# A change to a kernel

A Trainium2 kernel in Tile for eight cores. Each change is traced through the code before it is run; then its result is given, and at the end why.

## The inputs

From the reference program:

~~~python
D_MODEL = 1024
BATCH = 1
SEQ = 1024
DEPTH = 1
HEAD_DIM = 64
NSA_HEADS = 4
NSA_KV_HEADS = 1
NSA_GROUP = NSA_HEADS // NSA_KV_HEADS
CMP_BLOCK = 32
CMP_STRIDE = 16
SEL_BLOCK = 32
SEL_TOPK = 4
WINDOW = 512
FORCE_SCORE = 1.0e4
S5_WIDTH = 256
S5_GROUP = 16
S5_GROUPS = S5_WIDTH // S5_GROUP
S5_STATE = 64
SB_HEADS = 4
D_FF = 2048
CONV_WIDTH = 3
Q_BLOCK = 128
NORM_EPS = 1e-6
NEG_INF = -1e30
N_BRANCHES = 3
NSA_Q = NSA_HEADS * HEAD_DIM
NSA_KV = NSA_KV_HEADS * HEAD_DIM
SB_WIDTH = SB_HEADS * HEAD_DIM
OFF_NSA_Q = 0
OFF_CMP = OFF_NSA_Q + NSA_Q
OFF_SEL = OFF_CMP + 2 * NSA_KV
OFF_WIN = OFF_SEL + 2 * NSA_KV
OFF_NSA_G = OFF_WIN + 2 * NSA_KV
OFF_S5 = OFF_NSA_G + NSA_HEADS * 3
OFF_SB = OFF_S5 + S5_WIDTH
OFF_MG = OFF_SB + 3 * SB_WIDTH
IN_COLS = OFF_MG + N_BRANCHES * D_MODEL
kernel_name = 'hybrid_nsa_s5_stickbreak_convffn'
~~~

The reference program's inputs, by name, type and shape, before any split over the cores:

~~~text
x: bfloat16 [1, 1024, 1024]
norm_mix: bfloat16 [1, 1024]
w_in: bfloat16 [1, 1024, 4748]
nsa_q_gain: bfloat16 [1, 64]
nsa_k_gain: bfloat16 [1, 3, 64]
cmp_pe: bfloat16 [1, 32, 64]
cmp_wk: bfloat16 [1, 1, 32, 64, 64]
cmp_wv: bfloat16 [1, 1, 32, 64, 64]
s5_a_re: bfloat16 [1, 16, 64]
s5_a_im: bfloat16 [1, 16, 64]
s5_log_dt: bfloat16 [1, 16]
s5_b_re: bfloat16 [1, 16, 64, 16]
s5_b_im: bfloat16 [1, 16, 64, 16]
s5_c_re: bfloat16 [1, 16, 16, 64]
s5_c_im: bfloat16 [1, 16, 16, 64]
s5_d: bfloat16 [1, 16, 16]
s5_w_glu: bfloat16 [1, 256, 256]
w_br_nsa: bfloat16 [1, 256, 1024]
w_br_s5: bfloat16 [1, 256, 1024]
w_br_sb: bfloat16 [1, 256, 1024]
w_out: bfloat16 [1, 1024, 1024]
norm_ffn: bfloat16 [1, 1024]
w_up: bfloat16 [1, 1024, 4096]
conv_w: bfloat16 [1, 3, 4096]
conv_b: bfloat16 [1, 4096]
w_down: bfloat16 [1, 2048, 1024]
~~~

## The kernel

This version passes the check below. Parts that the changes do not touch are left out, as marked.

~~~python
import math
import numpy as np
import ml_dtypes
import concourse.bass as bass
import concourse.tile as tile
from concourse.libnrt import (PhysicalAddress, crosses_d2d, dma_engine_bitmask_d2d, dma_engine_full_bitmask,
                              logical_to_physical_core_id)
from concourse import mybir
from concourse.kernels.custom_comms.mesh import tile_mesh_alltoall_device
F32 = mybir.dt.float32
BF = mybir.dt.bfloat16
AF = mybir.ActivationFunctionType
OP = mybir.AluOpType
AX = mybir.AxisListType
NEG = -1e30
GROUPS = [list(range(8))]
MAGIC = 12582912.0
EPS = 1e-6
SLOPES = [2.0 ** (-2.0 * (i + 1)) for i in range(4)]
PAY = 102
def input_shard_spec():
    g = (None, ("core_a", "core_b", "hbm"), None)
    g4 = (None, ("core_a", "core_b", "hbm"), None, None)
    return {
        "s5_a_re": g, "s5_a_im": g, "s5_log_dt": (None, ("core_a", "core_b", "hbm")),
        "s5_b_re": g4, "s5_b_im": g4, "s5_c_re": g4, "s5_c_im": g4, "s5_d": g,
    }
# ... lines 28 to 95 left out
def kernel(tc, ins, outs):
    nc = tc.nc
    V, S, G, T = nc.vector, nc.scalar, nc.gpsimd, nc.tensor
# ... lines 99 to 109 left out
    with ExitStack() as es:
        cp = es.enter_context(tc.tile_pool(name="const", bufs=1))
        wst = es.enter_context(tc.tile_pool(name="wst", bufs=5))
        pp = es.enter_context(tc.tile_pool(name="psum", bufs=7, space=bass.MemoryType.PSUM))
        pacc = es.enter_context(tc.tile_pool(name="pacc", bufs=1, space=bass.MemoryType.PSUM))
        def chunk(shape, name):
            return wst.tile(shape, BF, name=name, tag="w")
        def ps(shape, dt=F32, name="ps"):
            return pp.tile(shape, dt, name=name, tag="ps")
        cur = {}
        KEEP = {"cb", "ptf", "gT", "cwT", "hTw", "epst", "onef", "xo", "xh", "Gt", "send", "recv", "oaT"}
        def c1(shape, dt=F32, name=None, tag=None):
            return (cp if name in KEEP else cur["c"]).tile(shape, dt, name=name, **({"tag": tag} if tag else {}))
        def w1(shape, dt=F32, name=None, bufs=None):
            return cur["w"].tile(shape, dt, name=name, tag=name, **({"bufs": bufs} if bufs else {}))
        done = set()
        def need(*names):
            while not all(n in done for n in names):
                yield
        def weave(*gens):
            gens = [g if isinstance(g, tuple) else (g, 1) for g in gens]
            while gens:
                for e in list(gens):
                    for _ in range(e[1]):
                        if next(e[0], gens) is gens:
                            gens.remove(e)
                            break
        pending, loaded = [], []
        def after(later, earlier, sync=False):
            tc.add_manual_dep(later.ins, earlier.ins.name, mybir.DependencyInfo(
                mybir.DependencyClass.Sync if sync else mybir.DependencyClass.NoSync, mybir.DependencyReason.DATA), reason="order")
        def act(out, in_, func, **kw):
            i = S.activation(out, in_, func, **kw)
            after(i, loaded[-1])
            pending.append(i)
        def table(set_name):
            ld = S.preload_act_table_set(set_name)
            for i in pending + loaded[-1:]:
                after(ld, i)
            pending.clear()
            loaded.append(ld)
        mix = ExitStack()
        cur["c"] = mix.enter_context(tc.tile_pool(name="mix", bufs=1))
        cur["w"] = mix.enter_context(tc.tile_pool(name="mixw", bufs=2))
        x = ins["x"]
        wr = ins["w_in"][0].rearrange("(k p) c -> p k c", p=128)
        cb = c1([128, cbc.shape[1]], BF, "cb")
        cf = c1([128, cfc.shape[1]], F32, "cf")
# ... lines 158 to 163 left out
        s5cn = c1([32, 2, 64], BF, "s5cn")
        g3 = c1([128, 4, 64], BF, "g3")
        ptf = c1([128, ptab.shape[2]], F32, "ptf")
        ptb = c1([128, 256], BF, "ptb")
# ... lines 168 to 170 left out
        A = c1([128, 512], BF, "sbA")
        G.memset(A[:], 0.0)
        pf = pacc.tile([128, 512], F32, name="pf", tag="acc")
        def keep_warm(n, tile):
            for _ in range(n):
                T.matmul(tile[:], A[:, 0:128], A[:], start=True, stop=True)
        keep_warm(8, pf)
        table("natural_log_exp_and_others")
        nc.sync.dma_start(out=cb[:, 0:128], in_=d_cb[:, 0:128])
        nc.sync.dma_start(out=xo[:], in_=x[0, bass.ds(128 * pid, 128), :])
        nc.sync.dma_start(out=xh[:], in_=x[0, bass.ds(xrow, 2), :])
        S.dma_start(out=nrm[0:8, :], in_=ins["norm_mix"][0].rearrange("(k p) -> k p", p=128))
        S.dma_start(out=nrm[8:16, :], in_=ins["norm_ffn"][0].rearrange("(k p) -> k p", p=128))
        nc.sync.dma_start(out=wA[:, :, 0:320], in_=wr[:, :, 0:320])
        nc.sync.dma_start(out=wA[:, :, 320:652], in_=wr[:, :, 320:652])
        nc.sync.dma_start(out=cf[:], in_=d_cf[:, :])
        nc.sync.dma_start(out=wB[:, :, 0:512], in_=wr[:, :, 652:1164])
        nc.sync.dma_start(out=wB[:, :, 512:1024], in_=wr[:, :, 1164:1676])
        S.dma_start(out=g3[:, 0, :], in_=ins["nsa_q_gain"][0:1, :].to_broadcast([128, 64]))
        S.dma_start(out=g3[:, 1:4, :].rearrange("p j d -> p (j d)"),
                    in_=ins["nsa_k_gain"][0].rearrange("j d -> (j d)").unsqueeze(0).to_broadcast([128, 192]))
        S.dma_start(out=s5p[:, 0:1], in_=ins["s5_a_re"][0].rearrange("g p -> (g p)").unsqueeze(1))
        S.dma_start(out=s5p[:, 1:2], in_=ins["s5_a_im"][0].rearrange("g p -> (g p)").unsqueeze(1))
        for g in range(2):
            S.dma_start(out=s5p[64 * g:64 * g + 64, 2:3], in_=ins["s5_log_dt"][0:1, g:g + 1].to_broadcast([64, 1]))
        ident = cb[:, 0:128]
        ident4 = ident.unsqueeze(1).to_broadcast([128, 4, 128])
# ... lines 198 to 201 left out
        identf = cf[:, 0:128]
        G.dma_start(out=s5b[:, 0, :], in_=ins["s5_b_re"][0].rearrange("g p c -> (g p) c"))
        G.dma_start(out=s5b[:, 1, :], in_=ins["s5_b_im"][0].rearrange("g p c -> (g p) c"))
        G.dma_start(out=s5cn[:, 0, :], in_=ins["s5_c_re"][0].rearrange("g c p -> (g c) p"))
        G.dma_start(out=s5cn[:, 1, :], in_=ins["s5_c_im"][0].rearrange("g c p -> (g c) p"))
        for t_ in range(4):
            G.dma_start(out=s5d[32 * t_:32 * t_ + 32, :], in_=ins["s5_d"][0].rearrange("g c -> (g c)").unsqueeze(1))
        cbias = ptf[:, 0:256].rearrange("p (h n) -> p h n", h=4)
        cok, selV, selC, selX, hmask = ptf[:, 256:320], ptf[:, 320:352], ptf[:, 352:384], ptf[:, 384:416], ptf[:, 416:546]
# ... lines 211 to 215 left out
        Qwin = c1([128, 512], BF, "Qwin")
        wk2 = c1([128, 32, 64], BF, "wk2")
        wv2 = c1([128, 16, 64], BF, "wv2")
        pe3 = c1([16, 128], BF, "pe3")
# ... lines 220 to 227 left out
        def part(*shape):
            n = math.prod(shape)
            off[0] += n
            v = front[:, off[0] - n:off[0]]
            names = "abcd"[:len(shape)]
            return v.rearrange("p (" + " ".join(names) + ") -> p " + " ".join(names), **dict(zip(names, shape)))
        sab, mine, nat, qk, hg, hlo = part(8, 256), part(4, 128), part(3, 128), part(2, 256), part(8, 130), part(8, 128)
        un = front[:, off[0]:off[0] + 256]
        G.memset(sab[:], 0.0)
        VV = c1([128, 12, 2, 65], BF, "VV")
        VVl = c1([128, 5, 2, 65], BF, "VVl")
        def rsq(out, in_, scale, p=128):
            act(out, in_, AF.Ln, bias=epst[0:p, :], scale=scale)
            act(out, out, AF.Exp, scale=-0.5)
        gT = c1([128, 16], F32, "gT")
        cwT = c1([128, 128], F32, "cwT")
        peT = c1([64, 32], BF, "peT")
        gq = c1([128, 3, 64], F32, "gq")
        peT3 = c1([128, 16], BF, "peT3")
        hTw = c1([128, 8, 130], BF, "hTw")
        U = c1([128, 256], BF, "U")
        shared = {}
        gb = gT[:, 0:8].unsqueeze(2)
        p_ = ps([128, 16], BF)
# ... lines 252 to 254 left out
        rs = c1([128, 2], F32, "rs")
        jk = w1([128, 1024], BF, "sbe")
        S.activation(jk[:], xo[:], AF.Square, accum_out=ss[:, 0:1])
        xt = [ps([128, 4, 128], BF) for _ in range(2)]
# ... lines 259 to 263 left out
        for j in range(2):
            k4 = slice(4 * j, 4 * j + 4)
            xf = w1([128, 4, 128], F32, "kct")
            V.tensor_tensor(xf[:], xt[j][:], gT[:, k4].unsqueeze(2).to_broadcast([128, 4, 128]), OP.mult)
            S.copy(hg[:, k4, 2:130], xf[:])
            V.tensor_tensor(hlo[:, k4], xf[:], hg[:, k4, 2:130], OP.subtract)
        V.tensor_tensor(hg[:, :, 0:2], xt2[:], gb.to_broadcast([128, 8, 2]), OP.mult)
        jk = w1([128, 1024], BF, "sbe")
        S.activation(jk[0:2, :], xh[:], AF.Square, accum_out=ss[0:2, 1:2])
        rsq(rs[:, 0:1], ss[:, 0:1], 1.0 / 1024)
        rsq(rs[0:2, 1:2], ss[0:2, 1:2], 1.0 / 1024, p=2)
        r1 = rs[:, 0:1]
        def tok(lhs_w, w0, w1_, lo=False):
            p_ = ps([128, w1_ - w0])
            for k in range(8):
                T.matmul(p_[:], hg[:, k, 2:130], lhs_w[:, k, w0:w1_], start=k == 0, stop=k == 7 and not lo)
            if lo:
                for k in range(8):
                    T.matmul(p_[:], hlo[:, k], lhs_w[:, k, w0:w1_], start=False, stop=k == 7)
            return p_
        qf = c1([128, 268], F32, "qf")
        keep_warm(4, pf)
        p1 = tok(wA, 0, 320, True)
        kcf = c1([128, 64], F32, "kcf")
        V.tensor_scalar(kcf[:], p1[:, 256:320], r1, None, OP.mult)
        V.tensor_copy(nat[:, 0, 0:64], kcf[:])
        V.tensor_tensor(nat[:, 0, 64:128], kcf[:], nat[:, 0, 0:64], OP.subtract)
        p2 = tok(wA, 320, 652)
        kv = p2[:, 64:320].rearrange("p (a b d) -> p a b d", a=2, b=2)
        kf = c1([128, 2, 64], F32, "kf")
        V.tensor_scalar(kf[:], kv[:, :, 0], r1, None, OP.mult)
        k2s = c1([128, 2], F32, "k2s")
        for i in range(2):
            jk2 = w1([128, 64], F32, "jk2", bufs=1)
            V.scalar_tensor_tensor(jk2[:], kf[:, i], 1.0, kf[:, i], OP.mult, OP.mult, accum_out=k2s[:, i:i + 1])
        rsq(k2s[:], k2s[:], 1.0 / 64)
        S.activation(nat[:, 2].rearrange("p (a d) -> p a d", a=2), p2[:, 0:64].unsqueeze(1).to_broadcast([128, 2, 64]), AF.Copy, scale=r1)
        S.activation(mine[:, 3].rearrange("p (a d) -> p a d", a=2), kv[:, :, 1], AF.Copy, scale=r1)
        V.tensor_tensor(nat[:, 1].rearrange("p (a d) -> p a d", a=2), kf[:], k2s[:].unsqueeze(2).to_broadcast([128, 2, 64]), OP.mult)
        p_ = ps([128, 3, 128], BF)
# ... lines 304 to 320 left out
            T.transpose(pq_[:, h], qk[:, 0, 64 * h:64 * h + 64], ident)
        for h in range(4):
            T.transpose(pk_[:, h], qk[:, 1, 64 * h:64 * h + 64], ident)
        S.activation(sab[:, :, 0:64].rearrange("p (h q) d -> p h q d", q=2),
                     p4[:, 256:512].rearrange("p (h d) -> p h d", h=4).unsqueeze(2).to_broadcast([128, 4, 2, 64]), AF.Copy, scale=r1)
        for q_ in range(2):
            V.tensor_copy(sab[0:64].rearrange("p (h q) f -> p h q f", q=2)[:, :, q_, 192:256],
                          pq_[:].rearrange("p h (i q) -> p h i q", q=2)[:, :, :, q_])
        sent2 = V.tensor_copy(sab[0:64].rearrange("p (h q) f -> p h q f", q=2)[:, :, :, 64:192],
                              pk_[:].unsqueeze(2).to_broadcast([64, 4, 2, 128]))
        V.tensor_scalar(qf[:, 0:256], p1[:, 0:256], r1, None, OP.mult)
        V.tensor_scalar(qf[:, 256:268], p2[:, 320:332], r1, None, OP.mult)
        done.add("q")
        held = []
        def hold(behind, **kw):
            held.append(nc.sync.dma_start(**kw))
            after(held[-1], behind, sync=True)
        hold(sent1, out=wk2[0:64], in_=ins["cmp_wk"][0, 0].rearrange("l d e -> d l e"))
        nc.sync.dma_start(out=pe2[:], in_=ins["cmp_pe"][0])
        nc.sync.dma_start(out=pe3[:], in_=ins["cmp_pe"][0].rearrange("(a b) d -> a (b d)", b=2))
        nc.sync.dma_start(out=wv2[:], in_=ins["cmp_wv"][0, 0].rearrange("(a b) d e -> (b d) a e", b=2))
        hold(sent2, out=cb[:, 128:], in_=d_cb[:, 128:])
        nc.sync.dma_start(out=ptb[:], in_=d_pbt[bass.ds(pid, 1), :, :].rearrange("o p f -> (o p) f"))
        nc.sync.dma_start(out=ptf[:], in_=d_ptab[bass.ds(pid, 1), :, :].rearrange("o p f -> (o p) f"))
        nc.sync.dma_start(out=Qwin[0:64, :], in_=d_qw[:, :])
        nc.sync.dma_start(out=KWl[0:64, :], in_=d_paug[bass.ds(pid, 1), :, :].rearrange("o p f -> (o p) f"))
        nc.sync.dma_start(out=Ksel[64:128, :], in_=d_ks[:, :])
        nc.sync.dma_start(out=Qsel[64:128, :], in_=d_qs[:, :])
        wmg = []
        for b in range(3):
            t = chunk([128, 8, 1024], f"wmg{b}")
            nc.sync.dma_start(out=t[:], in_=wr[:, :, 1676 + 1024 * b:2700 + 1024 * b])
            wmg.append(t)
            if b == 0:
                nc.sync.dma_start(out=cwn[0:96, :], in_=ins["conv_w"][0].rearrange("k (m p) -> (k m) p", p=128))
                nc.sync.dma_start(out=cwn[96:128, :], in_=ins["conv_b"][0].rearrange("(m p) -> m p", p=128))
        wbrg = chunk([128, 8, 1024], "wbr")
        wbr = wbrg[:, 0:6].rearrange("p (b k) c -> p b k c", b=3)
        wglu = wbrg[:, 6:8].rearrange("p a (b e) -> p (a b) e", e=256)
        for t_ in range(4):
            nc.sync.dma_start(out=wglu[32 * t_:32 * t_ + 32], in_=ins["s5_w_glu"][0].rearrange("(r c) e -> c r e", c=32))
        for b, nme in enumerate(("w_br_nsa", "w_br_s5", "w_br_sb")):
            nc.sync.dma_start(out=wbr[:, b], in_=ins[nme][0].rearrange("(k p) c -> p k c", p=128))
        wup = []
        wupr = ins["w_up"][0].rearrange("(k p) (v c) -> p k v c", p=128, v=2)
        KC2 = c1([128, 8, 128], BF, "KC2")
        KB = c1([128, 8, 128], BF, "KB")
        VCU = c1([128, 8, 128], BF, "VCU")
        VB = c1([128, 8, 128], BF, "VB")
        rab = c1([128, 8, 256], BF, "rab")
        ag = [KC2, KB, VCU, VB]
        with tc.collective(replica_groups=GROUPS, shared_outs=[t[:] for t in ag] + [rab[:]], sems=2) as cc:
            n1 = sum(cc.remote_dma_broadcast_einops(t[:], mine[:, i], remote_sem=cc.sems[0], repeat="R p f -> S p R f") for i, t in enumerate(ag))
# ... lines 374 to 381 left out
        are, aim = sf[:, 0:1], sf[:, 1:2]
        ph = c1([128, 2, 262], F32, "ph")
        sinT, cosT = ph[:, 0], ph[:, 1]
        E = c1([128, 5], F32, "E")
        PR = c1([128, 5], F32, "PR")
        PI = c1([128, 5], F32, "PI")
# ... lines 388 to 390 left out
        D = c1([128, 2, 5, 16], F32, "D")
        W = c1([128, 2, 4, 16], F32, "W")
        t5 = c1([128, 4, 5, 16], F32, "t5")
        CA = c1([128, 2, 8, 2, 16], BF, "CA")
        BP = c1([128, 2, 7, 2, 16], BF, "BP")
        WX = c1([128, 2, 4, 2, 16], BF, "WX")
# ... lines 397 to 400 left out
        def s5_small():
# ... lines 402 to 413 left out
            for i in range(2):
                rr = w1([128, 262], F32, "f512", bufs=1)
                V.tensor_scalar(rr[:], ph[:, i], MAGIC, MAGIC, OP.add, OP.subtract)
                V.tensor_tensor(ph[:, i], ph[:, i], rr[:], OP.subtract)
# ... lines 418 to 447 left out
            def products(vr, vi, n):
                sh = [128, n, 16]
                a = lambda v: v[:, 0:n].unsqueeze(2).to_broadcast(sh)
                b = lambda v: v.unsqueeze(1).to_broadcast(sh)
                for j, (u_, v_) in enumerate(((PR, vr), (PI, vi), (PR, vi), (PI, vr))):
                    G.tensor_tensor(t5[:, j, 0:n], a(u_), b(v_), OP.mult)
# ... lines 454 to 471 left out
        def s5_setup():
            yield from need("s5s")
            yield
            W1 = c1([128, 2, 128], BF, "W1")
            p_ = ps([128, 2, 128], BF)
            for i in range(2):
                T.transpose(p_[:, i], WX[:, i].rearrange("p t g c -> p (t g c)"), ident)
            V.tensor_copy(W1[:], p_[:])
            yield
            CAf = CA[:].rearrange("p i t g c -> p i (t g c)")
            BPf = BP[:].rearrange("p i t g c -> p i (t g c)")
            p_ = ps([128, 128])
            for t_ in range(4):
                for i in range(2):
                    o = 32 * (3 - t_)
                    T.matmul(p_[:], BPf[:, i, o:o + 128], CAf[:, i, o:o + 128], start=t_ == 0 and i == 0, stop=t_ == 3 and i == 1)
            dv = c1([128, 1], F32, "dv")
            G.tensor_copy(dv[:], s5d[:])
            TP = c1([128, 128], BF, "TP")
            V.scalar_tensor_tensor(TP[:], identf, dv[:], p_[:], OP.mult, OP.add)
            shared.update(W1=W1, CAf=CAf, TP=TP)
            done.add("s5p")
        ppe = c1([64, 2], F32, "ppe")
        Vsb = c1([128, 8, 2, 64], BF, "Vsb")
        gts = c1([128, 4, 3], F32, "gts")
        def prep():
            V.tensor_copy(wk2[64:128], wk2[0:64])
            p_ = ps([128, 48], BF)
            T.transpose(p_[0:64, 0:32], pe2[:], ident[0:32, 0:32])
            T.transpose(p_[:, 32:48], pe3[:], ident[0:16, 0:16])
            S.copy(peT[:], p_[0:64, 0:32])
            S.copy(peT3[:], p_[:, 32:48])
            yield
            p_ = ps([64, 2])
            for l in range(32):
                T.matmul(p_[:, 0:1], wk2[0:64, l], peT[:, l:l + 1], start=l == 0, stop=l == 31)
            for a in range(16):
                T.matmul(p_[:, 1:2], wv2[:, a], peT3[:, a:a + 1], start=a == 0, stop=a == 15)
            V.tensor_copy(ppe[:], p_[:])
            done.add("pe")
            yield
            p_ = ps([128, 130])
            T.matmul(p_[:, 2:130], rs[:, 0:1].to_broadcast([128, 128]), identf, start=True, stop=True)
            T.matmul(p_[:, 0:2], rs[0:2, 1:2].to_broadcast([2, 128]), identf[0:2, 0:2], start=True, stop=True)
            Rw = c1([128, 130], F32, "Rw")
            V.tensor_copy(Rw[:], p_[:])
            V.tensor_tensor(hTw[:], hg[:], Rw[:].unsqueeze(1).to_broadcast([128, 8, 130]), OP.mult)
            done.add("win")
        def gathered():
            V.tensor_copy(Ksel[0:64, :], KB[0:64].rearrange("p r t -> p (r t)"))
            V.tensor_copy(Kwin[64:128, 512:1536], KB[64:128].rearrange("p r t -> p (r t)"))
            V.tensor_copy(KWl[64:128, :], Kwin[64:128, bass.ds(128 * pid, 640)])
            done.add("kc")
            done.add("K")
            S.copy(VV[:, 4:12, :, 0:64], VB[:].rearrange("p r (b d) -> p r b d", b=2))
            G.tensor_copy(VVl[:], VV[:, bass.ds(pid, 5)])
            yield
            S.copy(Vsb[:], rab[:, :, 0:64].unsqueeze(2).to_broadcast([128, 8, 2, 64]))
            done.add("sb")
            done.add("V0")
            shared["pta"] = c1([128, 16, 512], BF, "pta", tag="hT")
            done.add("V")
            vf = VCU[:].rearrange("p r t -> p (r t)")
            V.tensor_copy(vf[64:128, 0:1023], vf[0:64, 1:1024])
            for t_ in range(4):
                V.tensor_copy(U[32 * t_:32 * t_ + 32].rearrange("p (r j) -> p r j", r=8),
                              rab[64:96, :, 64:192].rearrange("p r (j t) -> p r j t", t=4)[:, :, :, t_])
            done.add("U")
# ... lines 540 to 544 left out
        def branch(Q, rowp, natural, own, ownmask, ttiles, vsrc, gi, nm):
            mx = c1([128, 4, 3], F32, "mx" + nm)
            ns = len(natural)
            for h in range(4):
                for i, (rhs, m) in enumerate(natural):
                    p_ = ps([128, 512])
                    if m is not None:
                        T.matmul(p_[:, 0:128], ident, m, start=True, stop=False, skip_group_check=True)
                    T.matmul(p_[:], Q[:, 128 * h:128 * h + 128], rhs, start=m is None, stop=True, skip_group_check=True)
                    V.tensor_reduce(mx[:, h, i:i + 1], p_[:], AX.X, OP.max)
                    yield
            p_ = ps([128, 4, 128])
            for h in range(4):
                T.matmul(p_[:, h], Q[:, 128 * h:128 * h + 128], own, start=True, stop=False)
                T.matmul(p_[:, h], ident, ownmask, start=False, stop=True)
            V.tensor_reduce(mx[:, :, ns:ns + 1].rearrange("p h o -> p (h o)"), p_[:], AX.X, OP.max)
            done.add(nm + "max")
            yield
            m4 = c1([128, 4], F32, "m4" + nm)
            V.tensor_reduce(m4[:], mx[:, :, 0:ns + 1], AX.X, OP.max, negate=True)
            dg = w1([128, 4, 128], BF, "dg", bufs=1)
            V.tensor_tensor(dg[:], ident.unsqueeze(1).to_broadcast([128, 4, 128]), m4[:].unsqueeze(2).to_broadcast([128, 4, 128]), OP.mult)
            yield
            p_ = ps([1, 512])
            T.matmul(p_[:], ones[:, 0:1], dg[:].rearrange("p h q -> p (h q)"), start=True, stop=True)
            V.tensor_copy(Q[rowp:rowp + 1, :], p_[:])
            yield
            yield from need("V")
            pts = []
            pta = shared["pta"][:, 0:5] if nm == "w" else shared["pta"][:, 5:14]
            for i, (lhs, m) in enumerate(ttiles):
                p_ = ps([128, 512])
                T.matmul(p_[:], lhs, Q[:], start=True, stop=m is None)
                if m is not None:
                    T.matmul(p_[:], m, ident4, start=False, stop=True)
                pt = pta[:, i]
                act(pt, p_[:], AF.Exp)
                pts.append(pt)
                yield
            po = ps([128, 4, 65])
            for i, pt in enumerate(pts):
                for h in range(4):
                    T.matmul(po[:, h], pt[:, 128 * h:128 * h + 128], vsrc[i], start=i == 0 and h == 0, stop=i == len(pts) - 1 and h == 3,
                             skip_group_check=True)
            yield
            rd = c1([128, 4], F32, "rd" + nm)
            V.reciprocal(rd[:].unsqueeze(2), po[:, :, 64:65])
            V.tensor_tensor(rd[:], rd[:], gts[:, :, gi], OP.mult)
            ob = w1([128, 4, 64], F32, "t256", bufs=1)
            V.tensor_tensor(ob[:], po[:, :, 0:64], rd[:].unsqueeze(2).to_broadcast([128, 4, 64]), OP.mult)
            shared["ob" + nm] = ob
            if nm == "w":
                yield from need("oacc")
                V.tensor_tensor(oacc[:], oacc[:], ob[:], OP.add)
        def nsa_q():
            yield from need("q")
            pq = qf
            for j in range(3):
                after(V.tensor_tensor(gq[:, j], g3[:, 0], g3[:, 1 + j], OP.mult), sent2)
            V.tensor_scalar(gq[:], gq[:], 0.125, None, OP.mult)
            qsq = w1([128, 256], F32, "t256", bufs=1)
            S.activation(qsq[:], pq[:, 0:256], AF.Square)
            qss = c1([128, 4], F32, "qss")
            V.tensor_reduce(qss[:], qsq[:].rearrange("p (h d) -> p h d", h=4), AX.X, OP.add)
            rsq(qss[:], qss[:], 1.0 / 64)
            yield
            qn = c1([128, 4, 64], F32, "qn")
            V.tensor_tensor(qn[:], pq[:, 0:256].rearrange("p (h d) -> p h d", h=4), qss[:].unsqueeze(2).to_broadcast([128, 4, 64]), OP.mult)
            V.tensor_scalar(gts[:].rearrange("p a b -> p (a b)"), pq[:, 256:268], -1.0, 80.0, OP.mult, OP.min)
            act(gts[:], gts[:], AF.Exp)
            q3 = c1([128, 4, 2, 64], BF, "q3", tag="t6")
            qc = c1([128, 4, 64], F32, "qc", tag="t5")
            bc4 = lambda j: gq[:, j:j + 1].to_broadcast([128, 4, 64])
            V.tensor_tensor(qc[:], qn[:], bc4(0), OP.mult)
            G.tensor_tensor(q3[:, :, 1], qn[:], bc4(2), OP.mult)
            G.tensor_tensor(q3[:, :, 0], qn[:], bc4(1), OP.mult)
            yield
            QC = c1([64, 512], F32, "QC")
            p_ = ps([64, 512])
            for h in range(4):
                T.transpose(p_[:, 128 * h:128 * h + 128], qc[:, h], identf)
            S.copy(QC[:], p_[:])
            shared["QC"] = QC
            G.tensor_scalar(gts[:], gts[:], 1.0, None, OP.add)
            V.reciprocal(gts[:], gts[:])
            yield
            p_ = ps([128, 512], BF)
            for h in range(4):
                T.transpose(p_[:, 128 * h:128 * h + 128], q3[:, h].rearrange("p a d -> p (a d)"), ident)
            V.tensor_copy(Qwin[64:128, :], p_[64:128, :])
            V.tensor_copy(Qsel[0:64, :], p_[0:64, :])
            done.add("Q")
        def nsa_c():
            yield from need("kc", "pe")
            kcr = KC2[:].rearrange("p r (n b) -> p b (r n)", b=16)
            vcr = VCU[:].rearrange("p r (n b) -> p b (r n)", b=16)
            pk = ps([64, 64])
            for l in range(32):
                T.matmul(pk[:, 0:63], wk2[:, l], kcr[:, l % 16, l // 16:l // 16 + 63], start=l == 0, stop=l == 31)
            kcs = c1([64, 64], F32, "kcs")
            G.memset(kcs[:], 0.0)
            V.tensor_scalar(kcs[:, 0:63], pk[:, 0:63], ppe[:, 0:1], None, OP.add)
            yield
            jk2 = w1([64, 64], F32, "jk2", bufs=1)
            V.tensor_tensor(jk2[:], kcs[:], kcs[:], OP.mult)
            pn = ps([64, 64])
            T.matmul(pn[:], onef[0:64, 0:1].to_broadcast([64, 64]), jk2[:], start=True, stop=True)
            yield
            kss = c1([64, 64], F32, "kss")
            rsq(kss[:], pn[:], 1.0 / 64, p=64)
            KC = c1([64, 64], F32, "KC")
            V.tensor_tensor(KC[:], kcs[:], kss[:], OP.mult)
            yield from need("Q")
            QC = shared["QC"]
            pcs = ps([128, 4, 64])
            for h in range(4):
                T.matmul(pcs[:, h], QC[:, 128 * h:128 * h + 128], KC[:], start=True, stop=True)
            cs = c1([128, 4, 64], F32, "cs", tag="t5")
            V.tensor_tensor(cs[:], pcs[:], cbias, OP.add)
# ... lines 664 to 673 left out
            V.tensor_tensor(cs[:], cs[:], cok.unsqueeze(1).to_broadcast([128, 4, 64]), OP.mult)
            pcb = c1([128, 4, 64], BF, "pcb")
            G.tensor_copy(pcb[:], cs[:])
            yield
            P = c1([128, 66], F32, "P")
# ... lines 679 to 684 left out
            sc = c1([128, 36], F32, "sc")
            G.memset(sc[:, 32:36], -2.0)
            V.tensor_tensor(sc[:, 0:32], imp[:], selV, OP.mult)
            V.tensor_tensor(sc[:, 0:32], sc[:, 0:32], selC, OP.add)
            yield
            m8 = c1([128, 8], F32, "m8")
            V.max(m8[:], sc[:])
            V.memset(m8[:, 4:8], -2.0)
            sc2 = c1([128, 36], F32, "sc2")
            V.match_replace(sc2[:], m8[:], sc[:], -5.0)
            V.tensor_tensor(sc2[:, 0:32], sc2[:, 0:32], sc[:, 0:32], OP.is_equal)
            smk = c1([128, 32], BF, "smk")
            V.scalar_tensor_tensor(smk[:], sc2[:, 0:32], NEG, selX, OP.mult, OP.add)
            yield
            yield
            p_ = ps([32, 128], BF)
            T.transpose(p_[:], smk[:], ident)
            V.tensor_copy(Qsel[64:96, :].rearrange("p (h q) -> p h q", h=4), p_[:].unsqueeze(1).to_broadcast([32, 4, 128]))
            done.add("sel")
            yield
            yield from need("U")
            pvv = ps([64, 64])
            for a in range(16):
                T.matmul(pvv[:, 0:63], wv2[:, a], vcr[:, 2 * a % 16, a // 8:a // 8 + 63], start=a == 0, stop=a == 15)
            vcT = c1([64, 64], BF, "vcT")
            G.memset(vcT[:], 0.0)
            V.tensor_scalar(vcT[:, 0:63], pvv[:, 0:63], ppe[:, 1:2], None, OP.add)
            p_ = ps([64, 64], BF)
            T.transpose(p_[:], vcT[:], ident[0:64, 0:64])
            vcmp = c1([64, 64], BF, "vcmp")
            V.tensor_copy(vcmp[:], p_[:])
            yield
            p_ = ps([64, 4, 128], BF)
            for h in range(4):
                T.transpose(p_[:, h], pcb[:, h], ident)
            pcT = c1([64, 4, 128], BF, "pcT", tag="t6")
            S.copy(pcT[:], p_[:])
            yield
            poc = ps([128, 4, 64])
            for h in range(4):
                T.matmul(poc[:, h], pcT[:, h], vcmp[:], start=True, stop=True)
            V.tensor_tensor(oacc[:], poc[:], gts[:, :, 0:1].to_broadcast([128, 4, 64]), OP.mult)
            done.add("oacc")
        def nsa_w():
            yield from need("K", "Q")
            for _ in branch(Qwin, 0, [(KWl[:, 0:512], mw0)], KWl[:, 512:640], mown_w,
                            [(KWl[:, 128 * i:128 * i + 128], mw0 if i == 0 else (mown_w if i == 4 else None)) for i in range(5)],
                            [VVl[:, i, 1] for i in range(5)], 2, "w"):
                yield
            done.add("w")
        def nsa_s():
            yield from need("K", "Q", "U")
            V.tensor_copy(Kown[0:64, :], Ksel[0:64, bass.ds(128 * pid, 128)])
            V.tensor_copy(Kown[96:128, :], Ksel[96:128, bass.ds(128 * pid, 128)])
            yield from need("sel")
            for _ in branch(Qsel, 96, [(Ksel[:, 0:512], None), (Ksel[:, 512:1024], None)], Kown[:], mown_s,
                            [(Ksel[:, 128 * i:128 * i + 128], None) for i in range(8)] + [(Kown[:], mown_s)],
                            [VV[:, 4 + i, 0] for i in range(8)] + [VVl[:, 4, 0]], 1, "s"):
                yield
            yield from need("w")
            oab = c1([128, 256], BF, "oab")
            V.tensor_tensor(oab[:].rearrange("p (h d) -> p h d", h=4), oacc[:], shared["obs"][:], OP.add)
            p_ = ps([128, 2, 128], BF)
            for i in range(2):
                T.transpose(p_[:, i], oab[:, 128 * i:128 * i + 128], ident)
            V.tensor_copy(oaT[:, :, 2:130], p_[:])
            V.tensor_copy(send[:, :, 98:102].rearrange("p s (a b) -> p s a b", a=2),
                          oaT[:, :, 128:130].unsqueeze(1).to_broadcast([128, 8, 2, 2]))
        sps = {}
        def sb1():
            yield from need("sb")
            for kt in range(7, -1, -1):
                c0 = 128 * (kt // 2)
                N = 512 - c0
                p_ = ps([128, 512])
                T.matmul(p_[:, 0:N], rab[0:64, kt, 64:192], rab[0:64, kt // 2 * 2:8, 192:256], start=True, stop=True)
                e = w1([128, 512], F32, "sbe")
                S.activation(e[:, 0:N], p_[:, 0:N], AF.Abs)
                act(e[:, 0:N], e[:, 0:N], AF.Exp, scale=-1.0)
                act(e[:, 0:N], e[:, 0:N], AF.Ln, bias=onef[:])
                yield
                sp = c1([128, N], BF, f"sp{kt}")
                V.scalar_tensor_tensor(sp[:, 0:N], p_[:, 0:N], 0.0, e[:, 0:N], OP.max, OP.add)
                V.tensor_tensor(sp[:, 0:128], sp[:, 0:128], ptb[:, 128 * (kt % 2):128 * (kt % 2) + 128], OP.mult)
                sps[kt] = sp
                done.add(f"sp{kt}")
                yield
        def sb2():
            pos = pacc.tile([128, 512], F32, name="pos", tag="acc")
            def second(kt):
                c0 = 128 * (kt // 2)
                N = 512 - c0
                p_ = ps([128, 512])
                T.matmul(p_[:, 0:N], rab[0:64, kt, 64:192], rab[0:64, kt // 2 * 2:8, 192:256], start=True, stop=False)
                if kt < 7:
                    T.matmul(p_[:, 0:N], nones, A[:, c0:512], start=False, stop=False)
                T.matmul(p_[:, 0:N], tri, sps[kt][:, 0:N], start=False, stop=True)
                if kt > 0:
                    V.tensor_tensor(A[:, c0:512], A[:, c0:512], sps[kt][:, 0:N], OP.add)
                w = w1([128, 512], BF, "sw")
                act(w[:, 0:N], p_[:, 0:N], AF.Exp)
                yield
                V.scalar_tensor_tensor(w[:, 0:128], w[:, 0:128], 1.0, ptb[:, 128 * (kt % 2):128 * (kt % 2) + 128], OP.min, OP.mult)
                if N > 128:
                    V.tensor_scalar(w[:, 128:N], w[:, 128:N], 1.0, None, OP.min)
                T.matmul(pos[:, c0:512], Vsb[:, kt].rearrange("p a d -> p (a d)"), w[:, 0:N], start=kt == 7, stop=kt == 0, skip_group_check=True)
            yield from need("V0")
            for kt in range(7, -1, -1):
                yield from need(f"sp{kt}")
                yield from second(kt)
                yield
            posr = pos[:].rearrange("p (s i) -> p s i", s=8)
            S.copy(send[:, :, 34:98], posr)
            S.copy(send[:, 1:8, 33:34], posr[:, 0:7, 63:64])
        def s5_main():
            yield from need("U", "s5p")
            W1, CAf, TP = (shared[k] for k in ("W1", "CAf", "TP"))
            pv = ps([128, 2, 256])
            for i in range(2):
                T.matmul(pv[:, i], W1[:, i], U[:], start=True, stop=True)
            ta = c1([128, 2, 256], F32, "s5ta", tag="t1")
            tb_ = c1([128, 2, 256], F32, "s5tb", tag="t2")
            cj, sj = cosT[:, 1:257], sinT[:, 1:257]
            V.tensor_tensor(ta[:], pv[:], cj.unsqueeze(1).to_broadcast([128, 2, 256]), OP.mult)
            V.tensor_tensor(tb_[:], pv[:], sj.unsqueeze(1).to_broadcast([128, 2, 256]), OP.mult)
            yield
            G.tensor_tensor(ta[:, 0], ta[:, 0], tb_[:, 1], OP.add)
            G.tensor_tensor(ta[:, 1], ta[:, 1], tb_[:, 0], OP.subtract)
            yield
            ww = c1([128, 2, 257], F32, "ww", tag="t3")
            V.memset(ww[:, :, 0:1], 0.0)
            for i in range(2):
                V.tensor_tensor_scan(ww[:, i, 1:257], E[:, 4:5].to_broadcast([128, 256]), ta[:, i], 0.0, OP.mult, OP.add)
                yield
            cj, sj = cosT[:, 0:256], sinT[:, 0:256]
            G.tensor_tensor(ta[:], ww[:, :, 0:256], cj.unsqueeze(1).to_broadcast([128, 2, 256]), OP.mult)
            V.tensor_tensor(tb_[:], ww[:, :, 0:256], sj.unsqueeze(1).to_broadcast([128, 2, 256]), OP.mult)
            yield
            SS = c1([128, 2, 256], BF, "SS")
            V.tensor_tensor(SS[:, 0], ta[:, 0], tb_[:, 1], OP.subtract)
            V.tensor_tensor(SS[:, 1], ta[:, 1], tb_[:, 0], OP.add)
            yield
            yield
            py = ps([128, 256])
            T.matmul(py[:], TP[:], U[:], start=True, stop=False)
            for i in range(2):
                T.matmul(py[:], CAf[:, i, 128:256], SS[:, i], start=False, stop=i == 1)
            ysb = c1([128, 256], F32, "ysb")
            V.tensor_copy(ysb[:], py[:])
            shared["ysb"] = ysb
        Gt = c1([128, 8, 3, 130], BF, "Gt")
        def gates(bs):
            yield from need("win", "Q")
            for b in bs:
                if b == 1:
                    yield from need("smax")
                for d0 in (0, 3, 6):
                    nd = min(3, 8 - d0)
                    p_ = ps([128, 3, 130])
                    for d in range(nd):
                        dt = d0 + d
                        for k in range(8):
                            T.matmul(p_[:, d], wmg[b][:, k, 128 * dt:128 * dt + 128], hTw[:, k], start=k == 0, stop=k == 7)
                    S.copy(Gt[:, d0:d0 + nd, b], p_[:, 0:nd])
                    yield
        def misc():
            yield from need("sel")
            p_ = ps([128, 128], BF)
            T.transpose(p_[:], cwn[:], ident)
            V.tensor_copy(cwT[:], p_[:])
            yield
        gq_, gs_ = nsa_q(), s5_small()
        for g_ in (gq_, gq_, gs_, gs_):
            next(g_)
        weave(prep(), gathered(), gq_, nsa_c(), nsa_s(), nsa_w(), (sb1(), 2), (sb2(), 2), gs_, s5_setup(), s5_main(), gates((0, 1)), misc())
        wout = chunk([128, 8, 1024], "wout")
        nc.sync.dma_start(out=wout[:], in_=ins["w_out"][0].rearrange("(k p) c -> p k c", p=128))
        for j in range(3):
            t = chunk([128, 8, 2, 512], f"wup{j}")
            for v in range(2):
                nc.sync.dma_start(out=t[:, :, v, :], in_=wupr[:, :, v, 512 * j:512 * j + 512])
            wup.append(t)
        table("gelu_apprx_tanh_and_others")
        act(send[:, :, 1:33], shared["ysb"][:].rearrange("p (s j) -> p s j", s=8), AF.Gelu_apprx_tanh)
        V.tensor_copy(send[:, 1:8, 0:1], send[:, 0:7, 32:33])
        tile_mesh_alltoall_device(tc, recv[:], send[:], replica_groups=GROUPS)
        weave(gates((2,)))
        for b in range(3):
            act(Gt[:, :, b], Gt[:, :, b], AF.Tanh, scale=0.5)
            V.tensor_scalar(Gt[:, :, b], Gt[:, :, b], 1.0, None, OP.add)
        pw = [ps([128, 3, 130]) for _ in range(3)]
        for dt in range(8):
            cs_ = slice(128 * dt, 128 * dt + 128)
            p_ = pw[dt // 3][:, dt % 3]
            T.matmul(p_[:, 0:2], xh[:, cs_], shift[0:2, 2:4], start=dt % 3 == 0, stop=False, skip_group_check=True)
            T.matmul(p_, xo[:, cs_], shift, start=False, stop=False, skip_group_check=True)
        mix.close()
        cur["c"] = es.enter_context(tc.tile_pool(name="post", bufs=1, reuse_waits="tile"))
        cur["w"] = es.enter_context(tc.tile_pool(name="postw", bufs=2, reuse_waits="tile"))
# ... lines 884 to 888 left out
        wdn = []
        wdr = ins["w_down"][0].rearrange("(k p) c -> p k c", p=128)
        for j in range(2):
            t = c1([128, 8, 1024], BF, f"wdn{j}")
# ... lines 893 to 897 left out
        for d_ in late:
            after(d_, got, sync=True)
        ocT = c1([128, 2, 65, 2], BF, "ocT")
        rv = recv[:, :, 33:98].rearrange("p (a e b) i -> p a e i b", a=2, e=2)
# ... lines 902 to 905 left out
        YD = c1([128, 8, 4, 33], BF, "YD")
# ... lines 907 to 913 left out
        def merge(dt, bs):
            for b in bs:
                for k in range(2):
                    T.matmul(pm[dt][:, b], wbr[:, b, k, 128 * dt:128 * dt + 128], brs[b][:, k], start=k == 0, stop=k == 1)
# ... lines 918 to 927 left out
        for m in range(2):
            ze = w1([128, 132], F32, "ze")
            act(ze[:], pz[m][:, 0], AF.Tanh, scale=0.5)
            V.tensor_scalar(ze[:], ze[:], 0.5, 0.5, OP.mult, OP.add)
            V.tensor_tensor(obT[:, m].rearrange("p (j t) -> p t j", t=4), ze[:].rearrange("p (t j) -> p t j", t=4),
                            pz[m][:, 1].rearrange("p (t j) -> p t j", t=4), OP.mult)
        MT = c1([128, 8, 130], BF, "MT")
        def w_out(k):
            for dt in range(8):
                T.matmul(pw[dt // 3][:, dt % 3], wout[:, k, 128 * dt:128 * dt + 128], MT[:, k], start=False, stop=k == 7, skip_group_check=True)
        for dt in range(8):
            if dt < 2:
                merge(dt, (1,))
            else:
                pm.append(ps([128, 3, 130]))
                merge(dt, (0, 2, 1))
            p_ = pm[dt]
            tm = w1([128, 3, 130], BF, "tm", bufs=3)
            S.copy(tm[:], p_[:])
            V.tensor_tensor(tm[:], tm[:], Gt[:, dt], OP.mult)
# ... lines 948 to 977 left out
        def up(i):
# ... lines 979 to 981 left out
            for v in range(2):
                for k in range(8):
                    T.matmul(p_[:, v], wup[j][:, k, v, 128 * r:128 * r + 128], h2[:, k], start=k == 0, stop=k == 7)
            cv = w1([128, 2, 128], F32, "cv", bufs=4)
            uv = w1([128, 130], F32, "uv", bufs=4)
            ut = w1([128, 128], F32, "ut", bufs=4)
            gl = w1([128, 128], F32, "gl", bufs=4)
            u2 = w1([128, 128], F32, "u2", bufs=2)
            S.activation(cv[:, 0], p_[:, 0, 2:130], AF.Identity, scale=tap(2, i), bias=tap(3, i))
            mode = "pqpv"[i % 4]
            if mode == "v":
                S.activation(cv[:, 1], p_[:, 1, 2:130], AF.Identity, scale=tap(2, m), bias=tap(3, m))
            else:
                S.copy(uv[:], p_[:, 1])
                G.tensor_scalar(cv[:, 1], uv[:, 0:128], tap(0, m), tap(3, m), OP.mult, OP.add)
                if mode == "q":
                    S.activation(ut[:], p_[:, 1, 1:129], AF.Copy, scale=tap(1, m))
                    S.activation(u2[:], p_[:, 1, 2:130], AF.Copy, scale=tap(2, m))
                else:
                    G.tensor_scalar(ut[:], uv[:, 1:129], tap(1, m), None, OP.mult)
                G.tensor_tensor(cv[:, 1], cv[:, 1], ut[:], OP.add)
# ... lines 1003 to 1010 left out
        def glu(i, cv, uv, gl, mode):
            act(gl[:], cv[:, 0], AF.Gelu_apprx_tanh)
            if mode == "p":
                V.scalar_tensor_tensor(cv[:, 1], uv[:, 2:130], tap(2, 16 + i), cv[:, 1], OP.mult, OP.add)
            V.tensor_tensor(gv[:, i], gl[:], cv[:, 1], OP.mult)
# ... lines 1016 to 1067 left out
~~~

## The check

Each version is built for the chip and then run in the instruction-level simulator with its race detector on. The run must end, and the outputs must be finite and agree with the reference within bounds. A version can fail by a data race, a semaphore race, a deadlock, NaN or inf, wrong values, a read of memory that it has not written, or a refusal by the build. The simulator fills memory that was never written with NaN and refuses most reads of bytes that still belong to an earlier tile. Tile gives a tile its slot at its first write; tiles of one tag take their slots in the order in which the code first writes them, while other ready work may be reordered; a deadlock over slots is found when the kernel is built. The race detector takes semaphore waits and drains, with what follows from them, as order. Queue order serves between TensorE's matmuls and transposes, except in the row-tile case below; on another engine it does not order a compute instruction's write after an earlier compute instruction's read, whatever the distance. It also counts as data races, when nothing orders them, two engines on one PSUM bank and 32-partition quadrant, reads included; two matmuls from different row tiles of one tiling mode into one bank and quadrant; and two Pool instructions in which different Q7 cores both read or both write the same 16 partitions, the cores being counted from each operand's start partition. A wait on an engine's compute instruction covers its earlier compute instructions. Most reads of SBUF or PSUM bytes last written under another tensor's name are refused, padding included.

## Change 1, to the kernel above

~~~diff
--- before.py
+++ after.py
@@ -282,6 +282,9 @@
                     T.matmul(p_[:], hlo[:, k], lhs_w[:, k, w0:w1_], start=False, stop=k == 7)
             return p_
         qf = c1([128, 268], F32, "qf")
+        g3f = c1([128, 4, 64], F32, "g3f")
+        G.tensor_scalar(g3f[:], g3[:], 0.125, None, OP.mult)
+        G.tensor_tensor(gq[:], g3f[:, 1:4], g3[:, 0:1].to_broadcast([128, 3, 64]), OP.mult)
         keep_warm(4, pf)
         p1 = tok(wA, 0, 320, True)
         kcf = c1([128, 64], F32, "kcf")
@@ -336,6 +339,7 @@
             held.append(nc.sync.dma_start(**kw))
             after(held[-1], behind, sync=True)
         hold(sent1, out=wk2[0:64], in_=ins["cmp_wk"][0, 0].rearrange("l d e -> d l e"))
+        nc.sync.dma_start(out=wk2[64:128], in_=ins["cmp_wk"][0, 0].rearrange("l d e -> d l e"))
         nc.sync.dma_start(out=pe2[:], in_=ins["cmp_pe"][0])
         nc.sync.dma_start(out=pe3[:], in_=ins["cmp_pe"][0].rearrange("(a b) d -> a (b d)", b=2))
         nc.sync.dma_start(out=wv2[:], in_=ins["cmp_wv"][0, 0].rearrange("(a b) d e -> (b d) a e", b=2))
@@ -495,7 +499,6 @@
         Vsb = c1([128, 8, 2, 64], BF, "Vsb")
         gts = c1([128, 4, 3], F32, "gts")
         def prep():
-            V.tensor_copy(wk2[64:128], wk2[0:64])
             p_ = ps([128, 48], BF)
             T.transpose(p_[0:64, 0:32], pe2[:], ident[0:32, 0:32])
             T.transpose(p_[:, 32:48], pe3[:], ident[0:16, 0:16])
@@ -509,13 +512,14 @@
                 T.matmul(p_[:, 1:2], wv2[:, a], peT3[:, a:a + 1], start=a == 0, stop=a == 15)
             V.tensor_copy(ppe[:], p_[:])
             done.add("pe")
+        def window():
             yield
             p_ = ps([128, 130])
             T.matmul(p_[:, 2:130], rs[:, 0:1].to_broadcast([128, 128]), identf, start=True, stop=True)
             T.matmul(p_[:, 0:2], rs[0:2, 1:2].to_broadcast([2, 128]), identf[0:2, 0:2], start=True, stop=True)
             Rw = c1([128, 130], F32, "Rw")
             V.tensor_copy(Rw[:], p_[:])
-            V.tensor_tensor(hTw[:], hg[:], Rw[:].unsqueeze(1).to_broadcast([128, 8, 130]), OP.mult)
+            G.tensor_tensor(hTw[:], hg[:], Rw[:].unsqueeze(1).to_broadcast([128, 8, 130]), OP.mult)
             done.add("win")
         def gathered():
             V.tensor_copy(Ksel[0:64, :], KB[0:64].rearrange("p r t -> p (r t)"))
@@ -590,7 +594,7 @@
             rd = c1([128, 4], F32, "rd" + nm)
             V.reciprocal(rd[:].unsqueeze(2), po[:, :, 64:65])
             V.tensor_tensor(rd[:], rd[:], gts[:, :, gi], OP.mult)
-            ob = w1([128, 4, 64], F32, "t256", bufs=1)
+            ob = w1([128, 4, 64], F32, "t256" if nm == "w" else "obs", bufs=1)
             V.tensor_tensor(ob[:], po[:, :, 0:64], rd[:].unsqueeze(2).to_broadcast([128, 4, 64]), OP.mult)
             shared["ob" + nm] = ob
             if nm == "w":
@@ -599,9 +603,6 @@
         def nsa_q():
             yield from need("q")
             pq = qf
-            for j in range(3):
-                after(V.tensor_tensor(gq[:, j], g3[:, 0], g3[:, 1 + j], OP.mult), sent2)
-            V.tensor_scalar(gq[:], gq[:], 0.125, None, OP.mult)
             qsq = w1([128, 256], F32, "t256", bufs=1)
             S.activation(qsq[:], pq[:, 0:256], AF.Square)
             qss = c1([128, 4], F32, "qss")
@@ -637,7 +638,6 @@
         def nsa_c():
             yield from need("kc", "pe")
             kcr = KC2[:].rearrange("p r (n b) -> p b (r n)", b=16)
-            vcr = VCU[:].rearrange("p r (n b) -> p b (r n)", b=16)
             pk = ps([64, 64])
             for l in range(32):
                 T.matmul(pk[:, 0:63], wk2[:, l], kcr[:, l % 16, l // 16:l // 16 + 63], start=l == 0, stop=l == 31)
@@ -700,9 +700,12 @@
             p_ = ps([32, 128], BF)
             T.transpose(p_[:], smk[:], ident)
             V.tensor_copy(Qsel[64:96, :].rearrange("p (h q) -> p h q", h=4), p_[:].unsqueeze(1).to_broadcast([32, 4, 128]))
+            shared["pcb"] = pcb
             done.add("sel")
-            yield
-            yield from need("U")
+        def nsa_v():
+            yield from need("U", "sel")
+            vcr = VCU[:].rearrange("p r (n b) -> p b (r n)", b=16)
+            pcb = shared["pcb"]
             pvv = ps([64, 64])
             for a in range(16):
                 T.matmul(pvv[:, 0:63], wv2[:, a], vcr[:, 2 * a % 16, a // 8:a // 8 + 63], start=a == 0, stop=a == 15)
@@ -853,10 +856,33 @@
             T.transpose(p_[:], cwn[:], ident)
             V.tensor_copy(cwT[:], p_[:])
             yield
+        def focus(chain, n, *fill):
+            fill, at = [g if isinstance(g, tuple) else (g, 1) for g in fill], 0
+            live = True
+            while live or fill:
+                live = live and next(chain, None) != "end"
+                for _ in range(n if live else len(fill)):
+                    if not fill:
+                        break
+                    at %= len(fill)
+                    for _ in range(fill[at][1]):
+                        if next(fill[at][0], fill) is fill:
+                            fill.pop(at)
+                            at -= 1
+                            break
+                    at += 1
+        def chain():
+            yield from gq_
+            yield from nsa_c()
+            yield from nsa_s()
+            yield "end"
         gq_, gs_ = nsa_q(), s5_small()
         for g_ in (gq_, gq_, gs_, gs_):
             next(g_)
-        weave(prep(), gathered(), gq_, nsa_c(), nsa_s(), nsa_w(), (sb1(), 2), (sb2(), 2), gs_, s5_setup(), s5_main(), gates((0, 1)), misc())
+        for g_ in (gq_, window(), gathered(), gq_, prep()):
+            for _ in range(1 if g_ is gq_ else 9):
+                next(g_, None)
+        focus(chain(), 2, nsa_w(), (sb1(), 2), (sb2(), 2), gates((0, 1)), gs_, nsa_v(), s5_setup(), s5_main(), misc())
         wout = chunk([128, 8, 1024], "wout")
         nc.sync.dma_start(out=wout[:], in_=ins["w_out"][0].rearrange("(k p) c -> p k c", p=128))
         for j in range(3):
~~~

### Trace

1. Hunks in order.
 a. New tile `g3f` ([128,4,64] F32, 1 KiB per partition, pool `mix`); `gq` is now made by two Pool instructions.
 b. A second DMA fills `wk2[64:128]` from HBM.
 c. `prep` loses the Vector copy of `wk2`.
 d. `window()` is split off from `prep`; `hTw` moves from Vector to Pool.
 e. The second `ob` gets tag `obs` (1 KiB, `mixw`, bufs=1).
 f. `nsa_q` loses its `gq` lines and the edges on `sent2`.
 g. `nsa_c` is cut after `done.add("sel")`; the rest becomes `nsa_v`, with `pcb` handed over through `shared`.
 h. `focus` and `chain` replace `weave` for this phase. Order changes for tags `ps` (7), `dg` (1), `t256` (1).

2. `g3f`/`gq`. Is `g3` written before Pool reads it? `S.dma_start(out=g3[:, 0, :]...)` and the one for `g3[:, 1:4, :]` are emitted earlier under the same name, so Tile adds the waits. All operands are SBUF; Pool takes elementwise work. The product is 0.125·k·0.125·q if both factors come from `g3f`, but the second operand is `g3[:, 0:1]`, unscaled. One factor 0.125 results, as before. The broadcast [128,1,64] to [128,3,64] repeats the middle dim.

3. Pool neighbours. Both instructions start at partition 0, so core k keeps partitions 16k to 16k+15; the Trainium skill's warning concerns a core reading what another core wrote, which does not happen here. The removed edge to `sent2` was a NoSync ordering of Vector work, with no data behind it. The `gq` readers in `nsa_q` (`bc4(0)` on V, `bc4(1)`, `bc4(2)` on G) come later under the same name.

4. `wk2`. The copy moved `wk2[0:64]` to the upper half; the DMA brings the same `l d e -> d l e` view into partitions 64 to 127, 64 by 32 by 64. Destination partitions are dim 0. Is there a read before it lands? `nsa_c` reads `wk2[:, l]` over 128 partitions, emitted later, so it waits on both DMAs. `prep` reads only the lower half. Values are identical.

5. `window`. `rs` and `identf` are written well before. `p_` is in PSUM, and `V.tensor_copy(Rw[:], p_[:])` takes it to SBUF; Pool then reads `hg`, `Rw` and writes `hTw`, all SBUF, start partition 0. The rule that GpSimd cannot touch PSUM is kept. `hTw` has its own slot, and `gates` waits on `win`.

6. Start-up loop. `gq_` has been stepped twice, so it stands after `q3`. The tuple gives: one step (QC, gates, third yield); `window()` to its end; `gathered()` to its end (kc, K, sb, V0, V, U); `gq_` to its end, setting `Q`; `prep()` to its end, setting `pe`. Every `next` in this second loop has a default, so exhaustion raises nothing there. `yield from gq_` on a finished generator returns at once.

7. `focus`. Round: one chain step, then two fill steps round robin over nine. On a finished entry `pop(at)`, `at -= 1`, `at += 1` leaves `at` on the successor; an empty list breaks. `chain` yields "end", which makes `live` False and later False again through `live and`. Remaining fills run out. Does every `need` get met? `nsa_s` waits for `w`; `w` waits for `oacc`; `oacc` comes from `nsa_v`, which wants `U` and `sel`; `sel` comes from the chain earlier. `gates` waits for `smax`, set in the chain. No loop of waits in Python.

8. `ob`. Now branch s runs ahead and holds its `ob` until `w`. With one shared slot, `ob` of w would wait for the add of `shared["obs"]`, which waits for w. The separate tag `obs` removes that. `t256` then holds only `qsq` and w's `ob`.

9. PSUM slots. Tiles of tag `ps` with a read still to come at a yield: sb1's `p_`, one `po` per branch, `pn`. That is at most four among printed lines, against seven. `pvv`, `poc`, `pv`, `py` and the gates' tiles are read before a yield.

10. `dg`, bufs=1, used by both branches across a yield. Could it cycle? If code order were dg(w), dg(s), p_(s), p_(w): dg(s) waits for the matmul reading dg(w), that matmul first-writes p_(w), which must follow p_(s) in tag `ps`, and p_(s) needs dg(s). That would be a deadlock. So the order has to be found.
 Chain calls: kcs 1, pn 2, pcb 3, sc 4, smk 5, blank 6, then sel plus the first natural product 7, up to 14, own 15, dg(s) 16, p_(s) 17, each later by h, the count of yields in the left-out lines of `nsa_c`.
 `nsa_w` is visited at fill steps 1, 10, 19, 28, 37, 46, 55 if nothing ends, that is rounds 1, 5, 10, 14, 19, 23, 28; its sixth visit writes dg(w), its seventh p_(w). With `misc` dropping out, the sixth visit moves to about round 20 to 22.
 For h up to 4 dg(s) is emitted by call 20 and p_(s) one call later. A single w visit at most falls between them, so the order is dg(s), [dg(w)], p_(s), p_(w), which has no cycle: dg(w) only waits for a matmul that does not need it. The cycle needs h of about 5 or more in sixteen left-out lines, which the printed lines do not show.

11. Tags `t5`, `t6`. `qc`, `cs` and `t5` may share a slot, as the name suggests. `cs` is now first written in chain call 3, before the third step of `gs_` (fill step 5, round 3), earlier than before relative to `s5_small`. If `t5` comes after `cs`, it waits for the last use of `cs`, all chain work independent of S5. If `t5` was started before, `cs` waits for Pool products, a cycle only if those later steps need a PSUM tile queued behind the chain's. The deciding lines of `s5_small` are left out. `pcT` follows `q3`, whose transposes are emitted in start-up.

12. `pta` with tag `hT`. If that slot is `front`'s, its readers include `hg` in `window`, now emitted before `gathered` and before any branch writes `pta`. The order is safer than before.

13. `nsa_v`. `pcb` is stored before `done.add("sel")`; `vcr` is remade from `VCU`, whose shifted half is written in `gathered`. `kcs` and `vcT` are untouched. `oacc` is written once, then added to by w, then read by `nsa_s` after `need("w")`.

14. Space: growth is 2 KiB per partition; the total cannot be formed from the printed lines.

15. Weighing. No certain fault is found. Data, legality and values hold. The riskiest point is the shared `dg` slot under the new order; `focus(chain(), 2, ...)` puts dg(s) and p_(s) in consecutive rounds ahead of w's sixth visit, which closes it for a modest number of unseen yields. A deadlock over `dg` or `t5` remains the main alternative. A pass is the forecast.

Verdict before the run: it passes the check (chance of passing: 68 in 100).

### Result

The version passed the check.

## Why change 1 passed

A near version deadlocked:

~~~text
concourse.bass_interp.DeadlockException: Deadlock detected!
Tile t256_1238 (needed by I-1239, InstTensorTensor from kernel.py::598) is waiting for a slot of tag 't256' (without tag= or offset=, a tile's tag is its name) of pool 'mixw' (bufs=1); all of that tag's slots are held by t256_1146.
Tile wup2_1265 (needed by I-1266, InstDMACopy from kernel.py::891) is waiting for a slot of tag 'w' of pool 'wst' (bufs=5); all of that tag's slots are held by wbr_383, wmg2_381, wout_1257, wup0_1259, wup1_1262.
If the tiles on a line above must be live at the same time, raise bufs= for their tag or give some of them another tag.
[cut]
~~~

From that version to this one:

~~~diff
--- before.py
+++ after.py
@@ -520,5 +520,5 @@
             Rw = c1([128, 130], F32, "Rw")
             V.tensor_copy(Rw[:], p_[:])
-            V.tensor_tensor(hTw[:], hg[:], Rw[:].unsqueeze(1).to_broadcast([128, 8, 130]), OP.mult)
+            G.tensor_tensor(hTw[:], hg[:], Rw[:].unsqueeze(1).to_broadcast([128, 8, 130]), OP.mult)
             done.add("win")
         def gathered():
@@ -595,5 +595,5 @@
             V.reciprocal(rd[:].unsqueeze(2), po[:, :, 64:65])
             V.tensor_tensor(rd[:], rd[:], gts[:, :, gi], OP.mult)
-            ob = w1([128, 4, 64], F32, "t256", bufs=1)
+            ob = w1([128, 4, 64], F32, "t256" if nm == "w" else "obs", bufs=1)
             V.tensor_tensor(ob[:], po[:, :, 0:64], rd[:].unsqueeze(2).to_broadcast([128, 4, 64]), OP.mult)
             shared["ob" + nm] = ob
@@ -880,5 +880,5 @@
         for g_ in (gq_, gq_, gs_, gs_):
             next(g_)
-        for g_ in (gq_, gathered(), gq_, prep(), window()):
+        for g_ in (gq_, window(), gathered(), gq_, prep()):
             for _ in range(1 if g_ is gq_ else 9):
                 next(g_, None)
~~~

The weakest place is the single `t256` slot under the new schedule. `focus(chain(), ...)` lets `nsa_s` run its branch while `nsa_w` is one of nine fillers. The s branch's `ob` is stored in `shared["obs"]` and read only by the `oacc` add after `yield from need("w")`. The w branch's `ob` is added into `oacc` before `done.add("w")`.

In the near version both used `"t256"` with `bufs=1`. The message has `t256_1238`, needed by an `InstTensorTensor`, waiting while `t256_1146` holds the only slot. The instruction named, at line 598, is the write of `ob`, and only the s branch's `ob` has a last reader that waits for the other branch. So the holder is the s branch's `ob` and the waiter the w branch's. The holder is released only after the add that needs w's sum in `oacc`, and that sum needs the waiter: a cycle. The line on `wup2_1265` likely only follows from it.

The rule is in the message (a tag's tiles share its `bufs` slots) and the code: with `bufs=1`, the first-written tile's last reader may not depend on a later tile of that tag. `"t256" if nm == "w" else "obs"` gives s its own slot, leaving `t256` to `qsq` and w's `ob`.

The original kernel shared the slot safely because its `weave` evidently reached w's `ob` before s's; s also waited there for `sel`.

On a chip. No chip run of this version is shown, and a pass in the simulator leaves that open.

The trace in hindsight. The forecast was right. Step 8 decided it: it found the cycle over `t256` and the tag that removes it. Step 9 holds for the printed lines: `pvv`, `poc`, `pv`, `py`, `pcs` and the gates' tiles are read before a yield, so four is a safe upper bound there. The `dg` doubt of step 10 rested on the left-out lines of `nsa_c`, and steps 11 and 12 on those of `s5_small` and on guessed tag sharing; the pass settles that this build finds no deadlock over `dg`, `t5`, `t6` or `hT`.

To carry over. When a change reorders generators that share a `bufs=1` tag, find which tile of the tag is written first and check that its last reader does not wait for a result made from the later tile.
